# SSM layer and sparse-attention layer, each with a convolutional gated FFN

A Trainium2 kernel in raw Bass, and a series of changes to it. Each change is traced through the code, then its result is given.

The sync engine streams weight units of seven or eight 128-column blocks into the four `raw` slots; the scalar engine rounds each into `w_hi`, and the vector engine puts the remainder into `w_lo`. The tensor engine multiplies each tile into `ps[0]` or `ps[1]` in turn, the scalar engine copies the upper half to `cross`, and the vector engine adds the two halves and raises `tile_out`. Rounding and splitting run `RING` units ahead of the matmuls, with `unit_split` and `unit_used` guarding the slots. Around this stream stand the SSM scan by group, the gated FFN with its short convolution, and the attention over heads, whose probabilities are turned through `ps[6]` and `ps[7]`. Every order between engines comes from an explicit semaphore wait.

## The inputs

The reference program's inputs, by name, type and shape:

~~~text
x: float32 [1, 256, 2048]
mix_norm: float32 [2, 2048]
ffn_norm: float32 [2, 2048]
ssm_w_in: float32 [1, 2048, 10304]
ssm_conv_w: float32 [1, 4, 6144]
ssm_conv_b: float32 [1, 6144]
ssm_dt_bias: float32 [1, 64]
ssm_a_log: float32 [1, 64]
ssm_d: float32 [1, 64]
ssm_norm: float32 [1, 4096]
ssm_w_out: float32 [1, 4096, 2048]
nsa_w_in: float32 [1, 2048, 5168]
nsa_q_norm: float32 [1, 128]
nsa_k_norm: float32 [1, 128]
nsa_cmp_pos: float32 [1, 32, 128]
nsa_cmp_k_w1: float32 [1, 4096, 256]
nsa_cmp_k_w2: float32 [1, 256, 128]
nsa_cmp_v_w1: float32 [1, 4096, 256]
nsa_cmp_v_w2: float32 [1, 256, 128]
nsa_w_out: float32 [1, 2048, 2048]
gdn_w_in: float32 [0, 2048, 12352]
gdn_conv_w: float32 [0, 4, 8192]
gdn_a_log: float32 [0, 32]
gdn_dt_bias: float32 [0, 32]
gdn_norm: float32 [0, 128]
gdn_w_out: float32 [0, 4096, 2048]
sgu_w_in: float32 [0, 2048, 8192]
sgu_norm: float32 [0, 4096]
sgu_w_s: float32 [0, 16, 128, 128]
sgu_b_s: float32 [0, 16, 128]
sgu_w_out: float32 [0, 4096, 2048]
ffn_w_gu: float32 [2, 2048, 11264]
ffn_conv_w: float32 [2, 3, 5632]
ffn_conv_b: float32 [2, 5632]
ffn_w_down: float32 [2, 5632, 2048]
~~~

## The kernel

This version passes the check below. Parts that the changes do not touch are left out, as marked.

~~~python
from contextlib import ExitStack
import numpy as np
import concourse.bass as bass
from concourse import mybir
P = 128
T = 256
L = 128
D_TILES = 2048 // P
RING = 4
UNIT = 8
EPS = 1e-6
GROUPS = 8
GH = 8
HD = 64
XT_G = 4
HEADS = GROUPS * GH
S_TILES = XT_G * GROUPS
FFN_TILES = 5632 // P
KVG = 4
HPG = 4
NCMP = T // 16 - 1
CMP_L = 32
NEG = -1e30
FLOOR = -1e20
F32 = mybir.dt.float32
F32R = mybir.dt.float32r
ACT = mybir.ActivationFunctionType
ALU = mybir.AluOpType
AX = mybir.AxisListType
UNITS_OF = {16: [8, 8], 32: [8, 8, 8, 8], 44: [8, 7, 7, 8, 7, 7]}
CONST = {}
# ... lines 32 to 38 left out
N_CONST = _at
class Phase:
    def __init__(self, before, blocks, tiles, dram, first_tile=0, per_body=2):
        self.unit0 = before.unit0 + before.units if before else 0
        self.tile0 = before.tile0 + before.tiles if before else 0
        self.blocks, self.tiles, self.dram, self.first = blocks, tiles, dram, first_tile
        self.cuts = UNITS_OF[blocks]
        self.units = tiles * len(self.cuts)
        self.per_body = per_body
        self.body = per_body * len(self.cuts)
        self.n = tiles // per_body
        assert self.n == 1 or (self.body % RING == 0 and per_body % 2 == 0)
        self.sizes = [self.cuts[v % len(self.cuts)] for v in range(self.body)]
def trunk(nc, x_in, consts_in, head_in, w_ssm_in, w_ssm_out, w_gu0, w_gu1, w_down0, w_down1, w_nsa_in,
# ... lines 53 to 65 left out
    with ctx:
        def sb(name, shape, dt=F32, on=None):
            return (on or ctx).enter_context(nc.sbuf_tensor(name, shape, dt))
        def sem(name):
            return ctx.enter_context(nc.semaphore(name))
# ... lines 71 to 83 left out
        def col(name, i=0):
            a = CONST[name] + i
            return cst[:, a:a + 1]
# ... lines 87 to 146 left out
        ps = [ctx.enter_context(nc.psum_tensor(f"ps{i}", [P, 2 * T], F32)) for i in range(8)]
        cum_dram = nc.dram_tensor("cum_scratch", (HEADS, T), F32, kind="Internal").ap()
# ... lines 149 to 174 left out
        gpad_set, gconv_begun, gtap, gate_act = sem("gpad_set"), sem("gconv_begun"), sem("gtap"), sem("gate_act")
        h_formed, hid_rounded, hid_ready = sem("h_formed"), sem("hid_rounded"), sem("hid_ready")
        w2_landed, cin_formed, cin_rounded, cin_ready = sem("w2_landed"), sem("cin_formed"), sem("cin_rounded"), sem("cin_ready")
        chid_ready = sem("chid_ready")
        kcmp_done, vcmp_done, kcmp_out, vcmp_out = sem("kcmp_done"), sem("vcmp_done"), sem("kcmp_out"), sem("vcmp_out")
        ksq_ready, kss_done, kstd_ready, krs_ready, k_ready = sem("ksq_ready"), sem("kss_done"), sem("kstd_ready"), sem("krs_ready"), sem("k_ready")
        kqn_ready, vt_done, vt_ready = sem("kqn_ready"), sem("vt_done"), sem("vt_ready")
        gexp_ready, gsig_step, gt_done, gt_ready = sem("gexp_ready"), sem("gsig_step"), sem("gt_done"), sem("gt_ready")
        qsq_ready, qss_done, qstd_ready, rq_step = sem("qsq_ready"), sem("qss_done"), sem("qstd_ready"), sem("rq_step")
        floor_set, mask_zero, mask_ready = sem("floor_set"), sem("mask_zero"), sem("mask_ready")
        cmp_masked, cmp_max = sem("cmp_masked"), sem("cmp_max")
        staged, scores_done, masked, nm_ready, exp_done = sem("staged"), sem("scores_done"), sem("masked"), sem("nm_ready"), sem("exp_done")
        den_step, cf_ready, probs_ready, turned_p, pt0_ready = sem("den_step"), sem("cf_ready"), sem("probs_ready"), sem("turned_p"), sem("pt0_ready")
        o_done, pt1_ready, o_rounded, o_ready = sem("o_done"), sem("pt1_ready"), sem("o_rounded"), sem("o_ready")
        def loop(eng, first, n, body):
            if n - first == 1:
                body(first)
            elif n > first:
                with eng.Fori(first, n) as i:
                    body(i)
        def bodies(eng, p, body):
            loop(eng, 0, p.n - 1, lambda i: body(i, (p.sizes * 3)[RING:]))
            end = p.unit0 + p.units - p.body + RING
            body(p.n - 1, [unit_sizes[w] if w < len(unit_sizes) else 0 for w in range(end, end + p.body)])
        block = ctx.enter_context(nc.Block())
        @block.sync
        def _(sp):
            def load(p):
                per_tile = len(p.cuts)
                def body(i):
                    for v in range(p.body):
                        w = p.unit0 + v + i * p.body
                        slot = (p.unit0 + v) % RING
                        if not isinstance(w, int) or w >= RING:
                            sp.wait_ge(unit_split, w - RING + 1)
                        m = i * p.per_body + (v // per_tile + p.first)
                        c0, n = sum(p.cuts[:v % per_tile]), p.sizes[v]
                        sp.dma_start(raw[:, slot, 0:n * P], p.dram[m, :, c0 * P:(c0 + n) * P]).then_inc(raw_landed[slot], 16)
                body(0)
                loop(sp, 1, p.n, body)
            for name in order:
                load(ph[name])
            p = ph["down1"]
            def store(m):
                sp.wait_ge(tile_out, p.tile0 + 1 + m)
                sp.dma_start(out[:, m], resid[:, m]).then_inc(out_stored, 16)
            loop(sp, 0, D_TILES, store)
            sp.wait_ge(out_stored, 16 * D_TILES)
        @block.scalar
        def _(act):
# ... lines 225 to 228 left out
            def round_unit(c, n, i=0, step=0):
                if not n:
                    return
                w, slot = c + i * step, c % RING
                act.wait_ge(raw_landed[slot], (c // RING + 1) * 16 + i * (step * 16 // RING))
                if c >= RING:
                    act.wait_ge(unit_used, w - RING + 1)
                act.activation(w_hi[:, slot, 0:n * P], raw[:, slot, 0:n * P], ACT.Copy).then_inc(unit_rounded, 1)
            def take_cross(p, i, k, n=T):
                t = p.tile0 + k + i * p.per_body
                act.wait_ge(unit_used, p.unit0 + (k + 1) * len(p.cuts) + i * p.body)
                act.activation(cross[:, (p.tile0 + k) % 2, 0:n], ps[(p.tile0 + k) % 2][:, n:2 * n], ACT.Copy).then_inc(cross_copied, 1)
            def stream_norm(n, scratch):
                act.wait_ge(ssum_done, n + 1)
                act.activation(rstd[:], ps[2][:, 0:T], ACT.Sqrt, scale=1.0 / (D_TILES * P), bias=eps[:]).then_inc(std_ready, 1)
                for k in range(4):
                    act.wait_ge(norm_y, 4 * n + k + 1)
                    act.activation(xn[:, 4 * k:4 * k + 4, 0:T], scratch[k % 2][:], ACT.Copy).then_inc(xn_rounded, 1)
            for w in range(RING):
                round_unit(w, unit_sizes[w])
# ... lines 249 to 251 left out
            def dt_body(i, nxt):
# ... lines 253 to 261 left out
                act.wait_ge(cum_ready, 2)
                act.activation(wcum[0:HEADS, 6], wcum[0:HEADS, 5], ACT.Copy, scale=-1.0).then_inc(ncum_ready, 1)
                act.activation(wcum[0:HEADS, 7, 0], wcum[0:HEADS, 5, 0], ACT.Exp, scale=-1.0,
                               bias=wcum[0:HEADS, 5, 0, L - 1:L]).then_inc(wend_ready, 1)
            bodies(act, ph["dt"], dt_body)
            def conv_first(p, g, k, c):
                n = 6 * g + c
                act.wait_ge(tile_out, p.tile0 + k + 1 + g * p.per_body)
                act.wait_ge(conv_act, n)
                act.activation(cv[:], xpad[:, 3:3 + T], ACT.Identity, scale=cst[:, bass.ds(n * 4 + (CONST["ssm_conv_w"] + 3), 1)],
                               bias=cst[:, bass.ds(n + CONST["ssm_conv_b"], 1)]).then_inc(conv_begun, 1)
            def conv_silu(g, c):
                dst = xf[:, c] if c < XT_G else bc[:, c - XT_G]
                act.wait_ge(conv_tap, 3 * (6 * g + c) + 3)
                if c < XT_G:
                    act.wait_ge(xd_ready, g)
                else:
                    act.wait_ge(cex_ready, g)
                act.wait_ge(turned, g)
                act.activation(dst, cv[:], ACT.Silu).then_inc(conv_act, 1)
            def z_silu(g, t):
                act.wait_ge(tile_out, ph["ssm"].tile0 + 7 + t + g * ph["ssm"].per_body)
                act.activation(sz[:, t], sz[:, t], ACT.Silu).then_inc(z_act, 1)
            def scan_sbt(g):
                act.wait_ge(turned, g + 1)
                act.activation(sbt[:], ps[4][:, 0:3 * L], ACT.Copy).then_inc(sbt_ready, 1)
            def scan_ecum(g):
                act.wait_ge(cum_landed, 16 * (g + 1))
                act.activation(cex[:], wcum[:, :, 1], ACT.Exp).then_inc(ecum_ready, 1)
            def scan_decay(g):
                act.wait_ge(cum_masked, g + 1)
                for h in range(GH):
                    for c in range(2):
                        last = act.activation(wcum[:, h, c], wcum[:, h, c], ACT.Exp, bias=tk[:, 2 + c, bass.ds(g * GH + h, 1)])
                last.then_inc(decay_ready, 1)
            def scan_state(g):
                act.wait_ge(state_done, g + 1)
                act.activation(xw[:], ps[5][:], ACT.Copy).then_inc(state_ready, 1)
            def scan_square(g):
                act.wait_ge(yz_step, 2 * g + 2)
                act.activation(xdt[:].rearrange("p c n -> p (c n)"), yz[:].rearrange("p a t -> p (a t)"), ACT.Square).then_inc(ysq_ready, 1)
            def scan_std(g):
                act.wait_ge(gss_done, g + 1)
                act.activation(grs[:], ps[5][:, 0:T], ACT.Sqrt, scale=1.0 / (XT_G * P), bias=eps[:]).then_inc(gstd_ready, 1)
            def scan_round(g):
                act.wait_ge(yn_ready, g + 1)
                act.activation(y_ssm[:, bass.ds(g * XT_G, XT_G), 0:T], yz[:], ACT.Copy).then_inc(y_rounded, 1)
            def ssm_body(g, nxt, scan=True):
                p = ph["ssm"]
                for v in range(p.body):
                    round_unit(p.unit0 + RING + v, nxt[v], g, p.body)
                    k = v // 2
                    if v % 2:
                        take_cross(p, g, k)
                        if k < 6:
                            conv_first(p, g, k, k)
                    elif 1 <= k <= 6:
                        conv_silu(g, k - 1)
                    elif k >= 7:
                        z_silu(g, k - 7)
                    if scan:
                        for at, stage in SCAN_ACT:
                            if at == v:
                                stage(g - 1)
                    elif v == 11:
                        act.wait_ge(tk_formed, 1)
                        act.activation(tk[:], ps[3][:, 0:5 * HEADS].rearrange("p (a h) -> p a h", a=5), ACT.Copy).then_inc(tk_ready, 1)
                z_silu(g, 3)
            SCAN_ACT = ((1, scan_sbt), (2, scan_ecum), (4, scan_decay), (6, scan_state), (11, scan_square),
                        (13, scan_std), (15, scan_round))
            p = ph["ssm"]
            ssm_body(0, (p.sizes * 3)[RING:], scan=False)
            loop(act, 1, p.n - 1, lambda g: ssm_body(g, (p.sizes * 3)[RING:]))
            end = p.unit0 + p.units - p.body + RING
            ssm_body(p.n - 1, unit_sizes[end:end + p.body])
            for _, stage in SCAN_ACT:
                stage(GROUPS - 1)
            def out_tiles(p):
                per = len(p.cuts)
                def body(i, nxt):
                    for v in range(p.body):
                        round_unit(p.unit0 + RING + v, nxt[v], i, p.body)
                        if v % per == per - 1:
                            take_cross(p, i, v // per)
                bodies(act, p, body)
            def ffn(l, p_gu, p_down):
                stream_norm(1 + 2 * l, norm_f)
                def body(j, nxt):
                    jj = j + l * FFN_TILES
                    for v in range(4):
                        round_unit(p_gu.unit0 + RING + v, nxt[v], j, 4)
                        if v == 1:
                            take_cross(p_gu, j, 0)
                            act.wait_ge(tile_out, p_gu.tile0 + 1 + 2 * j)
                            act.wait_ge(gate_act, jj)
                            act.activation(gcv[:], gpad[:, 2:2 + T], ACT.Identity,
                                           scale=cst[:, bass.ds(j * 3 + (CONST["ffn_conv_w"] + 3 * l * FFN_TILES + 2), 1)],
                                           bias=cst[:, bass.ds(j + (CONST["ffn_conv_b"] + l * FFN_TILES), 1)]).then_inc(gconv_begun, 1)
                        if v == 2:
                            act.wait_ge(gtap, jj * 2 + 2)
                            act.wait_ge(h_formed, jj)
                            act.activation(gact[:], gcv[:], ACT.Silu).then_inc(gate_act, 1)
                        if v == 3:
                            take_cross(p_gu, j, 1)
                            act.wait_ge(h_formed, jj + 1)
                            act.activation(hid[:, bass.ds(j, 1), 0:T], up[:].rearrange("p (o t) -> p o t", o=1), ACT.Copy).then_inc(hid_rounded, 1)
                bodies(act, p_gu, body)
                out_tiles(p_down)
            out_tiles(ph["ssm_out"])
            ffn(0, ph["gu0"], ph["down0"])
            def plain_tiles(p, body_extra=None):
                per = len(p.cuts)
                def body(i, nxt):
                    for v in range(p.body):
                        round_unit(p.unit0 + RING + v, nxt[v], i, p.body)
                        if v % per == per - 1:
                            take_cross(p, i, v // per)
                bodies(act, p, body)
# ... lines 380 to 385 left out
            for i in range(2):
                act.wait_ge(cin_formed, i + 1)
                act.activation(cin[i][:, :, 0:KVG * NCMP], cin_f[i].rearrange("p l g n -> p l (g n)"),
                               ACT.Copy).then_inc(cin_rounded, 1)
            p = ph["cmp"]
            end = p.unit0 + RING
# ... lines 392 to 401 left out
            for g in range(KVG):
                act.wait_ge(vt_done, g + 1)
                act.activation(kvt[:, g].rearrange("p a d -> p (a d)"), ps[2 + g][:], ACT.Copy).then_inc(vt_ready, 1)
            act.wait_ge(kcmp_done, 1)
            act.activation(kcsq, ps[6][:, 0:KVG * NCMP], ACT.Square).then_inc(ksq_ready, 1)
# ... lines 407 to 422 left out
            def exps(g, h):
                u = h % 2
                act.wait_ge(nm_ready, g * HPG + (h + 1))
                for b in range(3):
                    for c in range(2):
                        rows = prc[:, u, c, 0:NCMP] if b == 0 else pr[:, u, b - 1, 0:L] if c == 0 else pr[:, u, b - 1, L:3 * L]
                        last = act.activation(rows, rows, ACT.Exp, scale=rq[:, c, bass.ds(g * HPG + h, 1)],
                                              bias=nm[:, u, 2 * b + c:2 * b + c + 1], accum_out=den[:, u, 2 * b + c:2 * b + c + 1])
                last.then_inc(exp_done, 1)
            def pt0_copy(g, h):
                act.wait_ge(turned_p, g * HPG + (h + 1))
                act.wait_ge(o_done, g * HPG + h)
                act.activation(pt[:, 0, 0:3 * L], ps[6][:, 0:3 * L], ACT.Copy)
                act.activation(pt[0:NCMP, 0, 3 * L:4 * L], ps[6][0:NCMP, 3 * L:4 * L], ACT.Copy).then_inc(pt0_ready, 1)
            def o_round(g, h):
                act.wait_ge(o_done, g * HPG + (h + 1))
                act.activation(o_nsa[:, bass.ds(g * HPG + h, 1), 0:T], ps[h % 2][:, 0:T].rearrange("p (o t) -> p o t", o=1),
                               ACT.Copy).then_inc(o_rounded, 1)
            def attend(g):
                exps(g, 0)
                exps(g, 1)
                pt0_copy(g, 0)
                exps(g, 2)
                o_round(g, 0)
                pt0_copy(g, 1)
                exps(g, 3)
                o_round(g, 1)
                pt0_copy(g, 2)
                o_round(g, 2)
                pt0_copy(g, 3)
                o_round(g, 3)
            loop(act, 0, KVG, attend)
            out_tiles(ph["nsa_out"])
            ffn(1, ph["gu1"], ph["down1"])
        @block.tensor
        def _(pe):
            def gemm_unit(p, i, v, x, n=T):
                per = len(p.cuts)
                k0, slot = sum(p.cuts[:v % per]), (p.unit0 + v) % RING
                k, t = v // per, p.tile0 + v // per
                acc = ps[t % 2]
                if v % per == 0 and (t >= 2 or not isinstance(i, int)):
                    pe.wait_ge(tile_out, t - 1 + i * p.per_body)
                pe.wait_ge(unit_split, p.unit0 + v + 1 + i * p.body)
                for b in range(p.sizes[v]):
                    kb = k0 + b
                    hi, lo = w_hi[:, slot, b * P:(b + 1) * P], w_lo[:, slot, b * P:(b + 1) * P]
                    if kb:
                        pe.matmul(acc[:, n:2 * n], lo, x[:, kb, 0:n], start=False, stop=False)
                    mm = pe.matmul(acc[:, 0:2 * n], hi, x[:, kb, 0:2 * n], start=(kb == 0), stop=(kb == p.blocks - 1))
                    if kb == 0:
                        mm = pe.matmul(acc[:, n:2 * n], lo, x[:, kb, 0:n], start=False, stop=False)
                mm.then_inc(unit_used, 1)
            def stream_norm(n):
                pe.wait_ge(ssq_step, D_TILES * (n + 1))
                pe.matmul(ps[2][:, 0:T], ones[:], ssq[:], start=True, stop=True).then_inc(ssum_done, 1)
            def gemm_first(n, p, x=None):
                for v in range(p.body):
                    if v < 2:
                        pe.wait_ge(xn_ready, 4 * n + 2 * v + 2)
                    gemm_unit(p, 0, v, xn)
            def gemm(p, x, first=0, n=T):
                def body(i):
                    for v in range(p.body):
                        gemm_unit(p, i, v, x, n)
                loop(pe, first, p.n, body)
# ... lines 489 to 492 left out
            def turn_dt():
                pe.wait_ge(ncum_ready, 1)
                pe.wait_ge(wend_ready, 1)
                for a, src in enumerate((wcum[0:HEADS, 4, 0], wcum[0:HEADS, 4, 1], wcum[0:HEADS, 6, 0], wcum[0:HEADS, 6, 1],
                                         wcum[0:HEADS, 7, 0])):
                    mm = pe.transpose(ps[3][:, a * HEADS:(a + 1) * HEADS], src, ident[0:HEADS, 0:HEADS])
                mm.then_inc(tk_formed, 1)
# ... lines 500 to 510 left out
            def scan_state(g):
                pe.wait_ge(xw_ready, g + 1)
                pe.wait_ge(sbt_ready, g + 1)
                pe.wait_ge(gstd_ready, g)
                pe.matmul(ps[5][:], sbt[:, 2 * L:3 * L], xw[:], start=True, stop=True).then_inc(state_done, 1)
# ... lines 516 to 527 left out
            def scan_sumsq(g):
                pe.wait_ge(ysq_ready, g + 1)
                sq = xdt[:].rearrange("p c n -> p (c n)")
                for t in range(XT_G):
                    mm = pe.matmul(ps[5][:, 0:T], ones[:], sq[:, t * T:(t + 1) * T], start=(t == 0), stop=(t == XT_G - 1))
                mm.then_inc(gss_done, 1)
            p = ph["ssm"]
            SCAN_PE = ((0, scan_turn), (4, scan_state), (8, scan_y), (12, scan_sumsq))
            def ssm_body(g, scan=True):
                for v in range(p.body):
                    gemm_unit(p, g, v, xn)
                    if scan:
                        for at, stage in SCAN_PE:
                            if at == v:
                                stage(g - 1)
                    elif v == 9:
                        turn_dt()
# ... lines 545 to 550 left out
            def ffn(l, p_gu, p_down):
                stream_norm(1 + 2 * l)
                gemm_first(1 + 2 * l, p_gu)
                gemm(p_gu, xn, first=1)
                pe.wait_ge(hid_ready, (l + 1) * FFN_TILES)
                gemm(p_down, hid)
            ffn(0, ph["gu0"], ph["down0"])
# ... lines 558 to 599 left out
            def scores(g, h):
                u = h % 2
                pe.wait_ge(masked, g * HPG + (h + 1))
                if h == 0:
                    pe.wait_ge(staged, g + 1)
# ... lines 605 to 607 left out
                    pe.matmul(s[:, 0:L], q_st[:, h, 0:L], kvf[:, bass.ds(key0, L)], start=True, stop=True)
                    mm = pe.matmul(s[:, L:3 * L], q_st[:, h, L:T], kvf[:, bass.ds(key0, T)], start=True, stop=True)
                for c in range(2):
                    mm = pe.matmul(ps[2 + 2 * u][:, 3 * L + c * NCMP:3 * L + (c + 1) * NCMP], q_st[:, h, c * L:(c + 1) * L],
                                   kcn[:, bass.ds(g * NCMP, NCMP)], start=True, stop=True)
                mm.then_inc(scores_done, 1)
            def turn_probs(g, h):
                u = h % 2
                pe.wait_ge(probs_ready, g * HPG + (h + 1))
                pe.wait_ge(pt0_ready, g * HPG + h)
                pe.wait_ge(pt1_ready, g * HPG + h)
                for b in range(2):
                    for a in range(3):
                        pe.transpose(ps[6 + b][:, a * L:(a + 1) * L], pr[:, u, b, a * L:(a + 1) * L], ident[:])
                    mm = pe.transpose(ps[6 + b][0:NCMP, 3 * L:4 * L], prc[:, u, b, 0:NCMP], ident[:])
                mm.then_inc(turned_p, 1)
            def outputs(g, h):
                o = ps[h % 2]
                pe.wait_ge(pt0_ready, g * HPG + (h + 1))
                pe.wait_ge(pt1_ready, g * HPG + (h + 1))
                pe.wait_ge(o_ready, g * HPG + (h + 1))
                for b in range(2):
                    pe.matmul(o[:, 0:T], v_st[:, 2 * b * P:(2 * b + 1) * P], pt[:, b, 0:T], start=(b == 0), stop=False)
                    pe.matmul(o[:, L:T], v_st[:, (2 * b + 1) * P:(2 * b + 2) * P], pt[:, b, T:3 * L], start=False, stop=False)
                for c in range(2):
                    mm = pe.matmul(o[:, c * L:(c + 1) * L], vcs[:], pt[0:NCMP, c, 3 * L:4 * L], start=False, stop=(c == 1))
                mm.then_inc(o_done, 1)
            def attend(g):
                scores(g, 0)
                scores(g, 1)
                turn_probs(g, 0)
                scores(g, 2)
                outputs(g, 0)
                turn_probs(g, 1)
                scores(g, 3)
                outputs(g, 1)
                turn_probs(g, 2)
                outputs(g, 2)
                turn_probs(g, 3)
                outputs(g, 3)
            pe.wait_ge(qstd_ready, 1)
            pe.wait_ge(tile_out, ph["q"].tile0 + D_TILES)
            loop(pe, 0, KVG, attend)
            pe.wait_ge(o_ready, 2 + D_TILES)
            gemm(ph["nsa_out"], o_nsa)
            ffn(1, ph["gu1"], ph["down1"])
        @block.vector
        def _(dve):
            TT, TS, STT = dve.tensor_tensor, dve.tensor_scalar, dve.scalar_tensor_tensor
            def split_unit(c, n, i=0, step=0):
                if not n:
                    return
                w, slot = c + i * step, c % RING
                dve.wait_ge(unit_rounded, w + 1)
                TT(w_lo[:, slot, 0:n * P], raw[:, slot, 0:n * P], w_hi[:, slot, 0:n * P].bitcast(F32), ALU.subtract).then_inc(unit_split, 1)
            def tile_sum(p, i, k, dst, n=T):
                dve.wait_ge(cross_copied, p.tile0 + k + 1 + i * p.per_body)
                TT(dst, ps[(p.tile0 + k) % 2][:, 0:n], cross[:, (p.tile0 + k) % 2, 0:n], ALU.add).then_inc(tile_out, 1)
            def stream_norm(n, scratch):
# ... lines 667 to 670 left out
                def rest(k):
                    dve.wait_ge(xn_rounded, 4 * n + k + 1)
                    TT(xn[:, 4 * k:4 * k + 4, T:2 * T], scratch[k % 2][:], xn[:, 4 * k:4 * k + 4, 0:T].bitcast(F32), ALU.subtract).then_inc(xn_ready, 1)
                for k in range(4):
                    if k >= 2:
                        dve.wait_ge(xn_ready, 4 * n + k - 1)
                    for c in range(4):
                        m = 4 * k + c
                        last = STT(scratch[k % 2][:, c], resid[:, m], col(name, n // 2 * D_TILES + m), rstd[:], ALU.mult, ALU.mult)
                    last.then_inc(norm_y, 1)
                    if k:
                        rest(k - 1)
# ... lines 683 to 694 left out
                def link(ins):
                    step[0] += 1
                    ins.then_inc(dt_step, 1)
                    dve.wait_ge(dt_step, step[0])
# ... lines 699 to 719 left out
            def conv_tile(p, g, k):
                n = 6 * g + k
                dve.wait_ge(conv_tap, 3 * n)
                tile_sum(p, g, k, xpad[:, 3:3 + T])
                dve.wait_ge(conv_begun, n + 1)
                for j in (2, 1, 0):
                    STT(cv[:], xpad[:, j:j + T], cst[:, bass.ds(n * 4 + (CONST["ssm_conv_w"] + j), 1)], cv[:], ALU.mult, ALU.add).then_inc(conv_tap, 1)
                    if j:
                        dve.wait_ge(conv_tap, 3 * n + (3 - j))
            def per_head(a, g):
                return tk[:, a, bass.ds(g * GH, GH)].unsqueeze(2).broadcast_to([P, GH, HD])
            def scan_xdt(g):
                dve.wait_ge(turned, g + 1)
                dve.wait_ge(tk_ready, 1)
                dve.wait_ge(gss_done, g)
                for c in range(2):
                    last = TT(xdt[:, c].rearrange("p (h d) -> p h d", h=GH), ps[2 + c][:].rearrange("p (h d) -> p h d", h=GH), per_head(c, g), ALU.mult)
                last.then_inc(xdt_ready, 1)
                dve.wait_ge(xdt_ready, g + 1)
                TT(xw[:].rearrange("p (h d) -> p h d", h=GH), xdt[:, 0].rearrange("p (h d) -> p h d", h=GH), per_head(4, g), ALU.mult).then_inc(xw_ready, 1)
            def scan_w(g):
                dve.wait_ge(decay_ready, g + 1)
                dve.wait_ge(sbt_ready, g + 1)
                for c in range(2):
                    last = TT(wcum[:, :, c], wcum[:, :, c], sbt[:, c * L:(c + 1) * L].unsqueeze(1).broadcast_to([P, GH, L]), ALU.mult)
                last.then_inc(w_ready, 1)
            def scan_yz(g):
                dve.wait_ge(y_done, g + 1)
                dve.wait_ge(xd_ready, g + 1)
                for b in range(2):
                    pair = yz[:, 2 * b:2 * b + 2].rearrange("p a t -> p (a t)")
                    last = TT(pair, ps[6 + b][:], pair, ALU.add)
                last.then_inc(yz_step, 1)
                dve.wait_ge(yz_step, 2 * g + 1)
                dve.wait_ge(z_act, 4 * g + 4)
                TT(yz[:], yz[:], sz[:], ALU.mult).then_inc(yz_step, 1)
            def scan_norm(g):
                dve.wait_ge(gstd_ready, g + 1)
                dve.reciprocal(grs[:], grs[:]).then_inc(grs_ready, 1)
                dve.wait_ge(grs_ready, g + 1)
                for t in range(XT_G):
                    last = STT(yz[:, t], yz[:, t], cst[:, bass.ds(g * XT_G + (CONST["ssm_norm"] + t), 1)], grs[:], ALU.mult, ALU.mult)
                last.then_inc(yn_ready, 1)
            def scan_rest(g):
                dve.wait_ge(y_rounded, g + 1)
                TT(y_ssm[:, bass.ds(g * XT_G, XT_G), T:2 * T], yz[:], y_ssm[:, bass.ds(g * XT_G, XT_G), 0:T].bitcast(F32), ALU.subtract).then_inc(y_ready, 1)
            SCAN_DVE = ((1, scan_xdt), (5, scan_w), (10, scan_yz), (14, scan_norm), (15, scan_rest))
            p = ph["ssm"]
            def ssm_body(g, nxt, scan=True):
                for v in range(p.body):
                    split_unit(p.unit0 + RING + v, nxt[v], g, p.body)
                    k = v // 2
                    if v % 2 and k < 6:
                        conv_tile(p, g, k)
                    if scan:
                        for at, stage in SCAN_DVE:
                            if at == v:
                                stage(g - 1)
                    if v % 2 and k >= 6:
                        tile_sum(p, g, k, sz[:, k - 6])
            dve.wait_ge(pad_set, 1)
            ssm_body(0, (p.sizes * 3)[RING:], scan=False)
            loop(dve, 1, p.n - 1, lambda g: ssm_body(g, (p.sizes * 3)[RING:]))
            end = p.unit0 + p.units - p.body + RING
            ssm_body(p.n - 1, unit_sizes[end:end + p.body])
            for _, stage in SCAN_DVE:
                stage(GROUPS - 1)
            def out_tiles(p):
                per = len(p.cuts)
                def body(i, nxt):
                    for v in range(p.body):
                        split_unit(p.unit0 + RING + v, nxt[v], i, p.body)
                        if v % per == per - 1:
                            k = v // per
                            t = (p.tile0 + k) % 2
                            m = i * p.per_body + k
                            row = resid[:, bass.ds(m, 1)].rearrange("p o t -> p (o t)")
                            dve.wait_ge(cross_copied, p.tile0 + k + 1 + i * p.per_body)
                            TT(row, row, cross[:, t], ALU.add).then_inc(resid_step, 1)
                            dve.wait_ge(resid_step, RESID[p.tile0] + k + 1 + i * p.per_body)
                            TT(row, ps[t][:, 0:T], row, ALU.add).then_inc(tile_out, 1)
                bodies(dve, p, body)
            RESID = {ph[a].tile0: D_TILES * n for n, a in enumerate(("ssm_out", "down0", "nsa_out", "down1"))}
            def ffn(l, p_gu, p_down):
                dve.memset(gpad[:, 0:2], 0.0).then_inc(gpad_set, 1)
                dve.wait_ge(gpad_set, l + 1)
                stream_norm(1 + 2 * l, norm_f)
                def body(j, nxt):
                    jj = j + l * FFN_TILES
                    for v in range(4):
                        split_unit(p_gu.unit0 + RING + v, nxt[v], j, 4)
                        if v == 1:
                            dve.wait_ge(gtap, jj * 2)
                            tile_sum(p_gu, j, 0, gpad[:, 2:2 + T])
                            dve.wait_ge(gconv_begun, jj + 1)
                            for a in (1, 0):
                                STT(gcv[:], gpad[:, a:a + T], cst[:, bass.ds(j * 3 + (CONST["ffn_conv_w"] + 3 * l * FFN_TILES + a), 1)],
                                    gcv[:], ALU.mult, ALU.add).then_inc(gtap, 1)
                                if a:
                                    dve.wait_ge(gtap, jj * 2 + 1)
                        if v == 3:
                            dve.wait_ge(hid_ready, jj)
                            tile_sum(p_gu, j, 1, up[:])
                            dve.wait_ge(tile_out, p_gu.tile0 + 2 + j * 2)
                            dve.wait_ge(gate_act, jj + 1)
                            TT(up[:], up[:], gact[:], ALU.mult).then_inc(h_formed, 1)
                            dve.wait_ge(hid_rounded, jj + 1)
                            row = hid[:, bass.ds(j, 1)].rearrange("p o t -> p (o t)")
                            TT(row[:, T:2 * T], up[:], row[:, 0:T].bitcast(F32), ALU.subtract).then_inc(hid_ready, 1)
                bodies(dve, p_gu, body)
                out_tiles(p_down)
            out_tiles(ph["ssm_out"])
            ffn(0, ph["gu0"], ph["down0"])
            def plain_tiles(p, dst):
                per = len(p.cuts)
                def body(i, nxt):
                    for v in range(p.body):
                        split_unit(p.unit0 + RING + v, nxt[v], i, p.body)
                        if v % per == per - 1:
                            tile_sum(p, i, v // per, dst(i * p.per_body + v // per))
                bodies(dve, p, body)
# ... lines 841 to 849 left out
            for i in range(2):
                for g in range(KVG):
                    for half in range(2):
                        a = CONST["pos"] + 16 * half
                        last = TT(cin_f[i][:, 16 * half:16 * half + 16, g],
                                  kv[:, 4 * i + g].rearrange("p (n l) -> p l n", l=16)[:, :, half:half + NCMP],
                                  cst[:, a:a + 16].unsqueeze(2).broadcast_to([P, 16, NCMP]), ALU.add)
                last.then_inc(cin_formed, 1)
            n = KVG * NCMP
            for i in range(2):
# ... lines 860 to 892 left out
            def mask(g, h):
                u = h % 2
                dve.wait_ge(scores_done, g * HPG + (h + 1))
                TT(prc[:, u, :, 0:NCMP], ps[2 + 2 * u][:, 3 * L:3 * L + 2 * NCMP].rearrange("p (c n) -> p c n", c=2), mskc[:], ALU.add).then_inc(cmp_masked, 1)
                for b in range(2):
                    for c, cut in enumerate((slice(0, L), slice(L, 3 * L))):
                        last = dve.tensor_tensor_reduce(pr[:, u, b, cut], ps[2 + 2 * u + b][:, cut], msk[:, cut], 1.0, NEG,
                                                        ALU.add, ALU.max, mx[:, u, 2 * b + 2 + c:2 * b + 3 + c])
                last.then_inc(masked, 1)
                dve.wait_ge(cmp_masked, g * HPG + (h + 1))
                dve.tensor_reduce(mx[:, u, 0:2], prc[:, u], AX.X, ALU.max).then_inc(cmp_max, 1)
                dve.wait_ge(cmp_max, g * HPG + (h + 1))
                dve.wait_ge(masked, g * HPG + (h + 3))
                STT(nm[:, u].rearrange("p (b c) -> p b c", b=3), mx[:, u].rearrange("p (b c) -> p b c", b=3), -1.0,
                    rq[:, :, bass.ds(g * HPG + h, 1)].rearrange("p c o -> p o c").broadcast_to([P, 3, 2]), ALU.mult, ALU.mult).then_inc(nm_ready, 1)
            def normalise(g, h):
                u = h % 2
                H = g * HPG + h
                dve.wait_ge(exp_done, H + 1)
                TS(den[:, u], den[:, u], 1e-30, None, ALU.max).then_inc(den_step, 1)
                dve.wait_ge(den_step, H * 2 + 1)
                dve.reciprocal(den[:, u], den[:, u]).then_inc(den_step, 1)
                dve.wait_ge(den_step, H * 2 + 2)
                TT(cf[:, u].rearrange("p (b c) -> p b c", b=3), den[:, u].rearrange("p (b c) -> p b c", b=3),
                   gate_t[:].rearrange("p c (b h) -> p b c h", b=3)[:, :, :, bass.ds(H, 1)].rearrange("p b c o -> p b (c o)"),
                   ALU.mult).then_inc(cf_ready, 1)
                dve.wait_ge(cf_ready, H + 1)
                for b in range(3):
                    for c in range(2):
                        rows = prc[:, u, c, 0:NCMP] if b == 0 else pr[:, u, b - 1, 0:L] if c == 0 else pr[:, u, b - 1, L:3 * L]
                        last = TS(rows, rows, cf[:, u, 2 * b + c:2 * b + c + 1], None, ALU.mult)
                last.then_inc(probs_ready, 1)
            def pt1_copy(g, h):
                dve.wait_ge(turned_p, g * HPG + (h + 1))
                dve.wait_ge(o_done, g * HPG + h)
                dve.tensor_copy(pt[:, 1, 0:3 * L], ps[7][:, 0:3 * L])
                dve.tensor_copy(pt[0:NCMP, 1, 3 * L:4 * L], ps[7][0:NCMP, 3 * L:4 * L]).then_inc(pt1_ready, 1)
            def o_rest(g, h):
                dve.wait_ge(o_rounded, g * HPG + (h + 1))
                row = o_nsa[:, bass.ds(g * HPG + h, 1)].rearrange("p o t -> p (o t)")
                TT(row[:, T:2 * T], ps[h % 2][:, 0:T], row[:, 0:T].bitcast(F32), ALU.subtract).then_inc(o_ready, 1)
            def attend(g):
                mask(g, 0)
                mask(g, 1)
                normalise(g, 0)
                mask(g, 2)
                pt1_copy(g, 0)
                normalise(g, 1)
                mask(g, 3)
                o_rest(g, 0)
                pt1_copy(g, 1)
                normalise(g, 2)
                o_rest(g, 1)
                pt1_copy(g, 2)
                normalise(g, 3)
                o_rest(g, 2)
                pt1_copy(g, 3)
                o_rest(g, 3)
            loop(dve, 0, KVG, attend)
            out_tiles(ph["nsa_out"])
            ffn(1, ph["gu1"], ph["down1"])
        @block.gpsimd
        def _(pool):
            pool.memset(ones[:], 1.0).then_inc(ones_set, 1)
            pool.memset(ident[:], 0.0).then_inc(ident_zero, 1)
            pool.wait_ge(ident_zero, 1)
# ... lines 959 to 961 left out
                def ready(m):
                    if p is None:
                        pool.wait_ge(x_landed[m // 4], 16)
                    else:
                        pool.wait_ge(tile_out, p.tile0 + 1 + m)
                def add(m):
                    ready(m)
                    row = resid[:, bass.ds(m, 1)].rearrange("p o t -> p (o t)")
                    pool.wait_ge(ssq_step, D_TILES * n + m)
                    pool.tensor_tensor(psq[:], row, row, ALU.mult).then_inc(sq_formed, 1)
                    pool.wait_ge(sq_formed, (D_TILES - 1) * n + m)
                    pool.tensor_tensor(ssq[:], ssq[:], psq[:], ALU.add).then_inc(ssq_step, 1)
# ... lines 974 to 984 left out
            pool.wait_ge(tk_ready, 1)
            def scan(g):
                pool.wait_ge(y_done, g)
                pool.dma_start(wcum[:].rearrange("p h c l -> p h (c l)"), cum_dram[bass.ds(g * GH, GH), :].partition_broadcast(P)).then_inc(cum_landed, 16)
# ... lines 989 to 993 left out
                def mask(c):
                    return pool.affine_select(out=wcum[:, :, c], in_=wcum[:, :, c], compare_op=ALU.is_ge, fill=NEG, base=0,
                                              pattern=[[0, GH], [1, L]], channel_multiplier=-1)
# ... lines 997 to 1015 left out
            def stage(g):
                pool.wait_ge(o_done, g * HPG)
                pool.tensor_copy(q_st, q[:, bass.ds(g * HPG, HPG)])
                pool.tensor_copy(v_st, kvt[:, bass.ds(g, 1)].rearrange("p o a d -> p (o a d)"))
                pool.tensor_copy(vcs[:], vcn[:, bass.ds(g, 1)].rearrange("p o d -> p (o d)")).then_inc(staged, 1)
            loop(pool, 0, KVG, stage)
            stream_squares(3, ph["nsa_out"])
def blocks_of(w, order=None):
    k, m = w.shape[0] // P, w.shape[1] // P
    b = w.reshape(k, P, m, P).transpose(2, 1, 0, 3).reshape(m, P, k * P)
    return np.ascontiguousarray(b if order is None else b[order])
def padded(w):
    return np.concatenate([w, np.zeros((w.shape[0], P - w.shape[1]), w.dtype)], axis=1)
def columns(v):
    return np.moveaxis(v.reshape(v.shape[:-1] + (-1, P)), -1, 0).reshape(P, -1)
def kernel(**inputs):
# ... lines 1032 to 1075 left out
    args = {k: nc.dram_tensor(k, v.shape, mybir.dt.from_np(v.dtype), kind="ExternalInput").ap() for k, v in arrays.items()}
    out = nc.dram_tensor("out", (P, D_TILES, T), F32, kind="ExternalOutput").ap()
# ... lines 1078 to 1082 left out
~~~

## The check

Each version is built for the chip and then run in the instruction-level simulator with its race detector on. The run must end, and the outputs must be finite and agree with the reference within bounds. A version can fail by a data race (a PSUM bank conflict among them), a semaphore race, a deadlock, NaN or inf, wrong values, a read of memory that it has not written, or a refusal by the build. The simulator fills memory that was never written with NaN and refuses most reads of bytes that still belong to an earlier tile.

## Change 1, to the kernel above

~~~diff
--- before.py
+++ after.py
@@ -778,8 +778,8 @@
                     if v % 2 and k >= 6:
                         tile_sum(p, g, k, sz[:, k - 6])
             dve.wait_ge(pad_set, 1)
-            ssm_body(0, (p.sizes * 3)[RING:], scan=False)
-            loop(dve, 1, p.n - 1, lambda g: ssm_body(g, (p.sizes * 3)[RING:]))
+            ssm_body(0, (p.sizes * 2)[RING:], scan=False)
+            loop(dve, 1, p.n - 1, lambda g: ssm_body(g, (p.sizes * 2)[RING:]))
             end = p.unit0 + p.units - p.body + RING
             ssm_body(p.n - 1, unit_sizes[end:end + p.body])
             for _, stage in SCAN_DVE:
@@ -809,7 +809,6 @@
                     for v in range(4):
                         split_unit(p_gu.unit0 + RING + v, nxt[v], j, 4)
                         if v == 1:
-                            dve.wait_ge(gtap, jj * 2)
                             tile_sum(p_gu, j, 0, gpad[:, 2:2 + T])
                             dve.wait_ge(gconv_begun, jj + 1)
                             for a in (1, 0):
@@ -818,7 +817,6 @@
                                 if a:
                                     dve.wait_ge(gtap, jj * 2 + 1)
                         if v == 3:
-                            dve.wait_ge(hid_ready, jj)
                             tile_sum(p_gu, j, 1, up[:])
                             dve.wait_ge(tile_out, p_gu.tile0 + 2 + j * 2)
                             dve.wait_ge(gate_act, jj + 1)
~~~

The vector engine's two look-ahead lists in the `ssm` phase are built from `p.sizes * 2`, and its waits on `gtap` and `hid_ready` before the two `tile_sum` calls in `ffn` are removed. Two things are to be checked: whether `gpad` is rewritten only after the previous body's taps have read it, and whether `up` is rewritten only after the subtract that forms `hid` has read it.

In body `jj` the vector engine sums into `gpad[:, 2:2 + T]`, and its two taps raise `gtap` to `2*jj + 2`. The scalar engine's read of `gpad` ends before the taps, by `dve.wait_ge(gconv_begun, jj + 1)`. The `Silu` runs `act.wait_ge(gtap, jj * 2 + 2)` before it raises `gate_act`, and at `v == 3` the vector engine runs `dve.wait_ge(gate_act, jj + 1)`. Body `jj + 1` thus starts with `gtap` at `2*(jj + 1)`, exactly the count the removed wait asked for.

`dve.wait_ge(hid_rounded, jj + 1)` closes the scalar engine's read of `up`. The subtract and the next `tile_sum` into `up` share the vector queue, which the Trainium skill's PSUM page calls strict FIFO. Between them that queue also waits for the next body's `gconv_begun`, raised only after the later `gpad` sum has completed. The read precedes the rewrite.

An `ssm` tile has two units of 8 blocks (`k = v // 2`), so `(p.sizes * 2)[RING:]` offers 36 eights for 20 steps.

Verdict: it passes the check.

Result: the version passed the check.

## Change 2, to the kernel above

~~~diff
--- before.py
+++ after.py
@@ -187,10 +187,12 @@
         den_step, cf_ready, probs_ready, turned_p, pt0_ready = sem("den_step"), sem("cf_ready"), sem("probs_ready"), sem("turned_p"), sem("pt0_ready")
         o_done, pt1_ready, o_rounded, o_ready = sem("o_done"), sem("pt1_ready"), sem("o_rounded"), sem("o_ready")
         def loop(eng, first, n, body):
-            if n - first == 1:
+            if n > first:
                 body(first)
-            elif n > first:
-                with eng.Fori(first, n) as i:
+            if n - first == 2:
+                body(first + 1)
+            elif n - first > 2:
+                with eng.Fori(first + 1, n) as i:
                     body(i)
         def bodies(eng, p, body):
             loop(eng, 0, p.n - 1, lambda i: body(i, (p.sizes * 3)[RING:]))
@@ -461,7 +463,7 @@
                 k0, slot = sum(p.cuts[:v % per]), (p.unit0 + v) % RING
                 k, t = v // per, p.tile0 + v // per
                 acc = ps[t % 2]
-                if v % per == 0 and (t >= 2 or not isinstance(i, int)):
+                if v % per == 0 and (not isinstance(i, int) or t + i * p.per_body >= 2):
                     pe.wait_ge(tile_out, t - 1 + i * p.per_body)
                 pe.wait_ge(unit_split, p.unit0 + v + 1 + i * p.body)
                 for b in range(p.sizes[v]):
~~~

`loop` now runs its first index, and a second one if only two remain, as plain Python calls, and `gemm_unit` decides its `tile_out` wait from `t + i * p.per_body`. Two things are to be checked: whether `loop` calls `body` once for each index in order at every length, and whether each integer `i` that reuses `ps[t % 2]` waits for that bank's earlier tile.

At length 0 `loop` emits nothing. At length 1 it calls `body(first)`, at length 2 also `body(first + 1)`, and from length 3 on `eng.Fori(first + 1, n)` covers the rest. Each index comes once and in order. In `load`, index 1 is now an integer, but `p.body` is a multiple of `RING` whenever `p.n` exceeds 1, so `w >= RING` holds and the `unit_split` wait stays.

`per_body` is even in every looped phase, so `ps[t % 2]` alternates with the global tile number G = `t + i * p.per_body`. The wait asks for `tile_out` at G - 1, which means tile G - 2, the bank's earlier tile, has been summed; that sum follows `cross_copied`, so the scalar engine's read is over too.

The tight case is `ssm`: after the single `dt` tile its `tile0` is 1, with ten tiles per body. At `i = 1`, `t` is 1 and G is 11; the test holds and the wait for 10 covers tile 9. Only tiles 0 and 1 skip it, and their banks are fresh.

Verdict: it passes the check.

Result: the version passed the check.

## Change 3, on top of change 2

~~~diff
--- before.py
+++ after.py
@@ -212,8 +212,7 @@
                         m = i * p.per_body + (v // per_tile + p.first)
                         c0, n = sum(p.cuts[:v % per_tile]), p.sizes[v]
                         sp.dma_start(raw[:, slot, 0:n * P], p.dram[m, :, c0 * P:(c0 + n) * P]).then_inc(raw_landed[slot], 16)
-                body(0)
-                loop(sp, 1, p.n, body)
+                loop(sp, 0, p.n, body)
             for name in order:
                 load(ph[name])
             p = ph["down1"]
@@ -463,7 +462,7 @@
                 k0, slot = sum(p.cuts[:v % per]), (p.unit0 + v) % RING
                 k, t = v // per, p.tile0 + v // per
                 acc = ps[t % 2]
-                if v % per == 0 and (not isinstance(i, int) or t + i * p.per_body >= 2):
+                if v % per == 0 and (t >= 2 or not isinstance(i, int)):
                     pe.wait_ge(tile_out, t - 1 + i * p.per_body)
                 pe.wait_ge(unit_split, p.unit0 + v + 1 + i * p.body)
                 for b in range(p.sizes[v]):
~~~

`load` drops its own `body(0)` and loops from 0, and the test in `gemm_unit` goes back to `t >= 2 or not isinstance(i, int)`. Two things are to be checked: whether `load` fetches each unit once, with the `unit_split` wait wherever a `raw` slot is reused, and whether every `gemm_unit` call with an integer `i` that reuses `ps[t % 2]` is ordered after that bank's last reader.

`loop(sp, 0, p.n, body)` calls `body(0)` with an integer and runs the later indices after it, so each unit is fetched once. An integer `w` below 4 skips the `unit_split` wait, and any other `w` waits for `w - RING + 1`, the split of the slot's previous unit. `load` is sound.

`loop` in the version it starts from passes its first index as a plain integer. After the single 128-column tile of `dt`, `ssm` has `tile0` 1 and ten tiles per body. Group 1 therefore reaches `gemm_unit` with integer `i = 1`, `v = 0` and `t = 1`. The test `t >= 2 or not isinstance(i, int)` is false, so no `tile_out` wait is emitted for tile 11, which writes `ps[1]`.

What remains is `unit_split` at `p.unit0 + 21`. That unit is rounded and split at step 16 of group 0. The scalar engine reads tile 9 from `ps[1]` in `take_cross` at step 17, after that rounding. The tensor engine's preceding wait, for tile 10, covers sums only through tile 8. Nothing orders the write after this read of the same bank.

Verdict: it fails with a data race.

Result: the version failed with a data race.

~~~text
PsumBankConflict: PSUM bank conflict (core 0): PE WRITE(ps1) and the earlier Activation READ(ps1) both use PSUM bank 1, partitions 0-31, and nothing orders them: the earlier instruction is Activation instruction #65 and engine PE is only synchronized with Activation instructions through #62. Two engines may not access one 2048-byte PSUM bank within the same 32-partition quadrant at the same time, reads included and whether or not their bytes overlap (here partitions 0-127 on Activation and 0-127 on PE): the bank is one single-ported RAM per partition and the hardware does not arbitrate. On trn2 the NEFF runs to completion and NRT reports TRAINIUM_NC_ERROR_TYPE_PSUM_COLLISION (NRT_EXEC_COMPLETED_WITH_ERR, code 1004), a colliding read can return corrupted data and a colliding Activation or DVE write is mostly dropped; measured for every pairing of a PE write, an Activation read or write and a DVE read or write in one block, clean across quadrants and across banks. Order the two with a semaphore wait, or put them on different banks. (neuron-cc's scheduler fences such pairs, in a pass concourse does not run; Tile serializes the accesses to each PSUM bank.)
[cut]
~~~

## Change 4, to the kernel above

~~~diff
--- before.py
+++ after.py
@@ -193,7 +193,7 @@
                 with eng.Fori(first, n) as i:
                     body(i)
         def bodies(eng, p, body):
-            loop(eng, 0, p.n - 1, lambda i: body(i, (p.sizes * 3)[RING:]))
+            loop(eng, 0, p.n - 1, lambda i: body(i, p.sizes))
             end = p.unit0 + p.units - p.body + RING
             body(p.n - 1, [unit_sizes[w] if w < len(unit_sizes) else 0 for w in range(end, end + p.body)])
         block = ctx.enter_context(nc.Block())
~~~

`bodies` now gives its looped bodies `p.sizes` as the sizes of the units ahead, in place of `(p.sizes * 3)[RING:]`. Two things are to be checked: whether the list has an entry for each `v` in every phase run through `bodies`, and whether entry `v` equals the size of the unit `RING` places later for each pattern in `UNITS_OF`, so that `w_hi` and `w_lo` hold every block `gemm_unit` reads.

`p.sizes` has `p.body` entries and each body indexes `nxt[v]` for `v` below `p.body`, so no index falls outside the list. At step `v` the entry is used for unit `p.unit0 + RING + v`, four places later.

For the cuts `[8, 8]` and `[8, 8, 8, 8]` every entry is 8, and a shift by four changes nothing. The down projections contract over the 44 blocks of `hid`, cut as `[8, 7, 7, 8, 7, 7]`, a pattern that repeats every three units; four is not a multiple of three. At `v = 2` the unit is number 6, of 8 blocks, while `p.sizes[2]` is 7. Steps 5, 8 and 11 fall short by one block as well.

The transfer brought 8 blocks and `gemm_unit` reads 8, but `round_unit` and `split_unit` wrote 7. Block 7 of `w_hi` and `w_lo` keeps an earlier unit's weights. Bodies 0 to 6 of 8 use this list, so 14 of 16 tiles take K blocks 7 and 29 against wrong weights, and `resid` receives those sums.

Verdict: it gives wrong values.

Result: the version gave wrong values.

~~~text
output 0 (1, 256, 2048): relative error 3.849e-01 (under 2e-2 is asked for); farthest at (0, 203, 795): 13.207798957824707 for -13.379656791687012
~~~
